# A change to a kernel

A Trainium2 kernel in Tile for eight cores. Each change is traced through the code before it is run; then its result is given, and at the end why.

## The inputs

From the reference program:

~~~python
D_MODEL = 1024
BATCH = 1
SEQ = 1024
DEPTH = 1
N_MEM = 256
DN_HEADS = 4
DN_HEAD_DIM = 128
DN_CONV = 4
DN_CHUNK = 64
SA_HEADS = 4
SA_HEAD_DIM = 64
SA_KV_RANK = 128
IDX_HEADS = 8
IDX_DIM = 64
IDX_TOPK_MAX = 256
QBLOCK = 128
MEM_HEADS = 4
MEM_HEAD_DIM = 64
DN_WIDTH = DN_HEADS * DN_HEAD_DIM
SA_WIDTH = SA_HEADS * SA_HEAD_DIM
MEM_WIDTH = MEM_HEADS * MEM_HEAD_DIM
MIX_WIDTH = DN_WIDTH + SA_WIDTH + MEM_WIDTH
IN_SPLITS = (
    DN_WIDTH, DN_WIDTH, DN_WIDTH, DN_WIDTH, DN_HEADS, DN_HEADS,
    SA_WIDTH, SA_KV_RANK, SA_WIDTH, IDX_HEADS * IDX_DIM, IDX_DIM, IDX_HEADS,
    MEM_WIDTH, MEM_WIDTH,
)
IN_WIDTH = sum(IN_SPLITS)
DEEPNORM_ALPHA = (2.0 * DEPTH) ** 0.25
DEEPNORM_BETA = (8.0 * DEPTH) ** -0.25
LN_EPS = 1e-5
RMS_EPS = 1e-6
kernel_name = 'hybrid_deltanet_dsa_memory_deepnorm'
_drawn_inputs = setup_float32
def setup_float32(seed: int = 0) -> dict:
    key = jax.random.key(0)
    ks = jax.random.split(key, 14)
    nrm = jax.random.normal
    x = nrm(ks[0], (BATCH, SEQ, D_MODEL), jnp.float32)
    mem = nrm(ks[1], (BATCH, N_MEM, D_MODEL), jnp.float32)
    w_in = nrm(ks[2], (DEPTH, D_MODEL, IN_WIDTH), jnp.float32) * D_MODEL ** -0.5
    v0 = 2 * DN_WIDTH
    w_in = w_in.at[:, :, v0:v0 + DN_WIDTH].multiply(DEEPNORM_BETA)
    conv_w = nrm(ks[3], (DEPTH, DN_CONV, 3 * DN_WIDTH), jnp.float32) * DN_CONV ** -0.5
    dn_a_log = jnp.log(jax.random.uniform(ks[4], (DEPTH, DN_HEADS), jnp.float32, 1.0, 16.0))
    dt = jnp.exp(jax.random.uniform(ks[5], (DEPTH, DN_HEADS), jnp.float32,
                                    float(np.log(1e-3)), float(np.log(1e-1))))
    dn_dt_bias = dt + jnp.log(-jnp.expm1(-dt))
    dn_norm_w = 1.0 + 0.02 * nrm(ks[6], (DEPTH, DN_HEAD_DIM), jnp.float32)
    kv_norm_w = 1.0 + 0.02 * nrm(ks[7], (DEPTH, SA_KV_RANK), jnp.float32)
    w_uk = nrm(ks[8], (DEPTH, SA_HEADS, SA_KV_RANK, SA_HEAD_DIM), jnp.float32) * SA_KV_RANK ** -0.5
    w_uv = nrm(ks[9], (DEPTH, SA_HEADS, SA_KV_RANK, SA_HEAD_DIM), jnp.float32) * (SA_KV_RANK ** -0.5 * DEEPNORM_BETA)
    w_mem_kv = nrm(ks[10], (DEPTH, D_MODEL, 2 * MEM_WIDTH), jnp.float32) * D_MODEL ** -0.5
    w_mem_kv = w_mem_kv.at[:, :, MEM_WIDTH:].multiply(DEEPNORM_BETA)
    w_out = nrm(ks[11], (DEPTH, MIX_WIDTH, D_MODEL), jnp.float32) * (MIX_WIDTH ** -0.5 * DEEPNORM_BETA)
    ln_g = 1.0 + 0.02 * nrm(ks[12], (DEPTH, D_MODEL), jnp.float32)
    ln_b = 0.02 * nrm(ks[13], (DEPTH, D_MODEL), jnp.float32)
    return {'x': x, 'mem': mem, 'w_in': w_in, 'conv_w': conv_w, 'dn_a_log': dn_a_log,
            'dn_dt_bias': dn_dt_bias, 'dn_norm_w': dn_norm_w, 'kv_norm_w': kv_norm_w,
            'w_uk': w_uk, 'w_uv': w_uv, 'w_mem_kv': w_mem_kv, 'w_out': w_out,
            'ln_g': ln_g, 'ln_b': ln_b}
def setup_float32(seed=0):
    import zlib
    import numpy as np
    out = dict(_drawn_inputs(seed))
    spreads = {}
    factors = {'mem': 6.608,
     'dn_a_log': 2.915,
     'dn_norm_w': 59.472,
     'kv_norm_w': 26.665,
     'w_uk': 2.796,
     'w_mem_kv': 5.886,
     'ln_g': 8.359,
     'ln_b': 7.939}
    for name, (base, spread) in spreads.items():
        noise = np.random.default_rng([zlib.crc32(name.encode()), seed]).standard_normal(out[name].shape)
        drawn = base * np.exp(spread * noise) if base else spread * noise
        out[name] = __import__('jax').numpy.asarray(drawn.astype(out[name].dtype))
    for name, factor in factors.items():
        out[name] = (out[name] * factor).astype(out[name].dtype)
    return out
def setup_inputs():
    return {k: jnp.asarray(v).astype(jnp.bfloat16) for k, v in setup_float32(0).items()}
~~~

## The kernel

This version passes the check below. Parts that the changes do not touch are left out, as marked.

~~~python
import math
import ml_dtypes
import numpy as np
import concourse.bass as bass
from concourse import mybir
from concourse.libnrt import PhysicalAddress, get_dma_mask_from_physical, logical_to_physical_core_id
F32 = mybir.dt.float32
BF = mybir.dt.bfloat16
FP16 = mybir.dt.float16
A = mybir.AluOpType
AF = mybir.ActivationFunctionType
AX = mybir.AxisListType
GROUPS = [list(range(8))]
ALPHA = 2.0 ** 0.25
NIT = 11
BIS_MID = 3.0
SHIFT = 2.0 ** -10
COARSE = range(1, 9)
def input_shard_spec():
    return {}
def _consts():
    i = np.arange(128)
# ... lines 23 to 61 left out
def kernel(tc, ins, outs):
    nc = tc.nc
    V, S, G, T = nc.vector, nc.scalar, nc.gpsimd, nc.tensor
# ... lines 65 to 76 left out
    def mm(tile, out_ap, lhsT, rhs, start=True, stop=True):
        ins_ = T.matmul(out_ap, lhsT=lhsT, rhs=rhs, start=start, stop=stop)
        _chain(tile, ins_)
        return ins_
    def tr(tile, out_ap, in_ap, ident):
        ins_ = T.transpose(out_ap, in_ap, ident)
        _chain(tile, ins_)
        return ins_
    NOSYNC = mybir.DependencyInfo(mybir.DependencyClass.NoSync, mybir.DependencyReason.DATA)
    SYNC = mybir.DependencyInfo(mybir.DependencyClass.Sync, mybir.DependencyReason.DATA)
    def after(a, b, kind=NOSYNC):
        tc.add_manual_dep(a.ins, b.ins.name, kind, reason="order")
    phase = {"pre": None, "members": []}
    def new_phase(name):
        pre = S.preload_act_table_set(name)
        for m in phase["members"]:
            after(pre, m)
        phase["pre"], phase["members"] = pre, []
    def act(out_ap, in_ap, func, **kw):
        ins_ = S.activation(out_ap, in_ap, func, **kw)
        if func in (AF.Ln, AF.Tanh):
            after(ins_, phase["pre"])
            phase["members"].append(ins_)
        return ins_
    def _chain(tile, ins_):
        prev = last.get(id(tile))
        if prev is not None:
            tc.add_manual_dep(
                ins_.ins, prev[1].ins.name,
                mybir.DependencyInfo(mybir.DependencyClass.NoSync, mybir.DependencyReason.DATA),
                reason="order in bank",
            )
        last[id(tile)] = (tile, ins_)
    with tc.sbuf_pool(name="sb", bufs=1) as sb, tc.psum_pool(name="pp", bufs=1) as pp:
        def st(shape, dt, name):
            return sb.tile(shape, dt, name=name)
        def ps(dt=F32, cols=None):
            cols = cols or (512 if dt == F32 else 1024)
            return pp.tile([128, cols], dt, name="ps", tag="ps", bufs=3)
        def qs(dt=F32):
            return pp.tile([128, 512 if dt == F32 else 1024], dt, name="qs", tag="qs", bufs=1)
        def big():
            return pp.tile([128, 1024], F32, name="big", tag="big", bufs=1)
# ... lines 120 to 124 left out
        xo = st([128, 1024], BF, "xo")
        xh = sb.tile([128, 4, 1024], BF, name="xh", tag="B8a", bufs=1)
# ... lines 127 to 133 left out
        wqi = sb.tile([128, 8, 512], BF, name="wqi", tag="B8b", bufs=1)
        nc.sync.dma_start(wqi[:], win[:, :, 2696:3208])
        mem = sb.tile([128, 2, 1024], BF, name="mem", tag="B4m", bufs=1)
# ... lines 137 to 168 left out
        with tc.manual_schedule(engines={mybir.EngineType.PE, mybir.EngineType.DVE, mybir.EngineType.Activation}):
# ... lines 170 to 182 left out
            with tc.collective(replica_groups=GROUPS, shared_outs=[allk[:]], sems=1, stream="ag1") as cc:
# ... lines 184 to 186 left out
                after(i_tick, i_payk, SYNC)
                cc.wait_inc(cc.sems[0], 16, acquire=[allk[:]])
            wcol = st([128, 8], F32, "wcol")
            p = ps()
# ... lines 191 to 204 left out
            memT = sb.tile([128, 8, 256], BF, name="memT", tag="B4c", bufs=1)
            def mem_t(t):
                p = ps(BF) if t else qs(BF)
                for kt in range(8):
                    tr(p, p[:, kt * 128 : kt * 128 + 128], mem[:, t, kt * 128 : kt * 128 + 128], ident)
                V.tensor_copy(memT[:, :, t * 128 : t * 128 + 128], p[:].rearrange("p (a b) -> p a b", a=8))
            late = []
            def ld(out_ap, in_ap):
                i_ = nc.sync.dma_start(out_ap, in_ap)
                late.append(i_)
                after(i_, i_tick, SYNC)
                if len(late) > 1:
                    after(i_, late[-2])
            ld(xh[:, 2:4, :], xhv[:, 2:4, :])
            ld(xhalo[:], x[0, bass.ds(half * 509, 3), :])
            wdn = sb.tile([128, 8, 4, 128], BF, name="wdn", tag="B8c", bufs=1)
            def load_wdn(b):
                ld(wdn[:, :, b, :], w_in[0][:, bass.ds(h * 128 + 512 * b, 128)].rearrange("(kt p) n -> p kt n", p=128))
            load_wdn(1)
            ld(wbq[:], win[:, :, 2048:2312])
            load_wdn(0)
            wc = st([128, 8, 128], BF, "wc")
            ld(wc[:], win[:, :, 2312:2440])
            cmk = sb.tile([128, 1024], BF, name="cmk", tag="B2c", bufs=1)
            ld(cmk[:], d_cm[bass.ds(pid, 1), :, :].rearrange("o p c -> p (o c)"))
            ld(cb[:, 256:1152], d_cb[:, 256:1152])
            load_wdn(2)
            load_wdn(3)
            ld(mem[:], ins["mem"][0].rearrange("(t p) c -> p t c", p=128))
            wqz = st([128, 8, 2, 64], BF, "wqz")
            wkv = st([128, 8, 2, 64], BF, "wkv")
            for b in range(2):
                ld(wqz[:, :, b, :], w_in[0][:, bass.ds(h * 64 + 3280 + 256 * b, 64)].rearrange("(kt p) n -> p kt n", p=128))
            wzs = st([128, 8, 256], BF, "wzs")
            ld(wzs[:], win[:, :, 2440:2696])
            for b in range(2):
                ld(wkv[:, :, b, :], ins["w_mem_kv"][0][:, bass.ds(h * 64 + 256 * b, 64)].rearrange("(kt p) n -> p kt n", p=128))
            wuk = st([128, 4, 64], BF, "wuk")
            wuv = st([128, 4, 64], BF, "wuv")
            ld(wuk[:], ins["w_uk"][0].rearrange("h r d -> r h d"))
            ld(wuv[:], ins["w_uv"][0].rearrange("h r d -> r h d"))
            k2 = st([128, 1536], BF, "k2")
            G.memset(k2[:], 0.0)
            ld(k2[0:2, :], d_k2[:])
            ld(k2[64:66, :], d_k2[:])
            wo = st([128, 6, 1024], BF, "wo")
            ld(wo[:], ins["w_out"][0, 0:768, :].rearrange("(kt p) n -> p kt n", p=128))
            wom = sb.tile([128, 4, 1024], BF, name="wom", tag="B8a", bufs=1)
            ld(wom[64:128, :, :], ins["w_out"][0, 768:1024, :].rearrange("(kt p) n -> p kt n", p=64))
            xTh = [sb.tile([128, 4, 512], BF, name="xT%d" % e, tag="B4x%d" % e, bufs=1) for e in range(2)]
            def xt(kt, sl=slice(0, 512)):
                return xTh[kt // 4][:, kt % 4, sl]
            xhT = st([128, 8, 4], BF, "xhT")
            wb2 = st([128, 8, 2], BF, "wb2")
            def x_part(t):
                for e in range(2):
                    p = ps(BF)
                    for kt in range(4):
                        tr(p, p[:, kt * 128 : kt * 128 + 128], xh[:, t, (4 * e + kt) * 128 : (4 * e + kt) * 128 + 128], ident)
                    (S.copy if e else V.tensor_copy)(xTh[e][:, :, t * 128 : t * 128 + 128], p[:, 0:512].rearrange("p (a b) -> p a b", a=4))
            def x_halo():
                p = ps(BF)
                for kt in range(8):
                    tr(p, p[:, kt * 4 : kt * 4 + 3], xhalo[:, kt * 128 : kt * 128 + 128], ident[0:3, 0:3])
                V.tensor_copy(xhT[:, :, 0:3], p[:, 0:32].rearrange("p (a b) -> p a b", a=8)[:, :, 0:3])
# ... lines 270 to 272 left out
            def gate_mm():
                gp = gt["p"] = ps()
                for n in range(4):
                    for kt in range(8):
                        mm(gp, gp[:, 2 * n : 2 * n + 2], xt(kt, slice(n * 128, n * 128 + 128)), wb2[:, kt, :], kt == 0, kt == 7)
                graw = gt["raw"] = st([128, 4, 2], F32, "graw")
                S.copy(graw[:], gp[:, 0:8].rearrange("p (a b) -> p a b", a=4))
# ... lines 280 to 284 left out
            def gate_tanh():
                act(g4[:, 0, :], gt["raw"][:, :, 0:1].rearrange("p a o -> p (a o)"), AF.Tanh, scale=0.5)
                G.tensor_scalar(btok[:], g4[:, 0, :], 1.0, 0.5, op0=A.add, op1=A.mult)
            beta = st([128, 512], BF, "beta")
            def gate_beta():
                p = ps()
                for n in range(4):
                    mm(p, p[:, n * 128 : n * 128 + 128], btok[:, n : n + 1].to_broadcast([128, 128]), ident)
                S.copy(beta[:], p[:])
            ga = g4[:, 5, :]
            def hs_prep():
                V.tensor_copy(hs[:, 0:3], hsc[:, 0:3])
                act(nA[:], hs[:, 1:2], AF.Exp)
                V.tensor_scalar(nwh[:], hs[:, 2:3], 0.5, None, op0=A.mult)
            def gate_soft():
                araw = gt["raw"][:, :, 1:2].rearrange("p a o -> p (a o)")
                act(g4[:, 1, :], araw, AF.Abs, bias=hs[:, 0:1])
                act(g4[:, 2, :], g4[:, 1, :], AF.Exp, scale=-1.0)
                act(g4[:, 3, :], g4[:, 2, :], AF.Ln, bias=col(2))
                G.tensor_scalar(g4[:, 4, :], araw, hs[:, 0:1], 0.0, op0=A.add, op1=A.max)
                G.tensor_tensor(g4[:, 4, :], g4[:, 4, :], g4[:, 3, :], op=A.add)
                G.tensor_scalar(ga, g4[:, 4, :], nA[:], -1.0, op0=A.mult, op1=A.mult)
            gcol = st([128, 4], F32, "gcol")
            E = st([128, 512], BF, "E")
# ... lines 309 to 312 left out
            def gate_cum():
                pcum = ps()
                mm(pcum, pcum[:, 0:4], triu, ga)
                S.copy(gcol[:], pcum[:, 0:4])
                grep = gt["rep"] = ps()
                for n in range(4):
                    mm(grep, grep[:, n * 128 : n * 128 + 128], g4[:, 5, n : n + 1].to_broadcast([128, 128]), triu)
            def gate_dec():
                grep = gt["rep"]
                dif = sb.tile([128, 512], F32, name="dif", tag="T2", bufs=6)
# ... lines 323 to 338 left out
            kqp = {}
            def kq_proj(b, part=None):
                if part in (None, 0):
                    kqp[b] = ps()
                p = kqp[b]
                for kt in range(8) if part is None else range(4 * part, 4 * part + 4):
                    mm(p, p[:], wdn[:, kt, b, :], xt(kt), kt == 0, kt == 7)
                if part in (None, 1):
                    S.copy(hp[:, b, 3:515], p[:])
            def kq_halo(bs, ring=ps):
                p = ring()
                for b in bs:
                    for kt in range(8):
                        mm(p, p[:, 4 * b : 4 * b + 3], wdn[:, kt, b, :], xhT[:, kt, 0:3], kt == 0, kt == 7)
                n0, n1 = bs[0], bs[-1] + 1
                src = p[:, 4 * n0 : 4 * n1].rearrange("p (a b) -> p a b", b=4)[:, :, 0:3]
                if n0 == 2:
                    S.activation(hp[:, n0:n1, 0:3], src, AF.Copy, scale=halfc)
                else:
                    V.tensor_scalar(hp[:, n0:n1, 0:3], src, halfc, None, op0=A.mult)
            cvp, cth = {}, {}
            def kq_conv_mm(b):
                py = cvp[b] = ps()
                for j in range(4):
                    mm(py, py[:], cd[:, b * 4 + j, :], hp[:, b, j : j + 512], j == 0, j == 3)
            def kq_conv_th(b):
                th = cth[b] = sb.tile([128, 512], F32, name="th", tag="T2", bufs=6)
                act(th[:], cvp[b][:], AF.Tanh, scale=0.5)
            def kq_x2(b):
                x2[b] = st([128, 512], BF, "x2%d" % b)
                V.scalar_tensor_tensor(x2[b][:], cth[b][:], 1.0, cvp[b][:], op0=A.add, op1=A.mult)
            sc = big()
            rls = {}
            def S_(i):
                j, c = i // 2, i % 2
                p = pa.tile([128, 512], F32, name="lg", tag="lg%d" % (i % 3), bufs=1) if i % 3 else qs()
                T.matmul(p[:].rearrange("p (a b) -> p a b", a=4), lhsT=qiT[j % 2][:, j // 2, :], rhs=allk[:, 4 * c : 4 * c + 4, :], start=True, stop=True)
                rl = rls[i] = sb.tile([128, 512], FP16, name="rl", tag="rl", bufs=4)
                if c == 0:
                    S.activation(rl[:], p[:], AF.Relu)
                else:
                    V.tensor_scalar(rl[:], p[:], 0.0, None, op0=A.max)
            def A_(i):
                j, c = i // 2, i % 2
                T.matmul(sc[:, 512 * c : 512 * c + 512], lhsT=dgs[:, j, :], rhs=rls[i][:], start=j == 0, stop=j == 7)
            xn = {}
            pn = {}
            def rstd(key, sq, mul, add):
                p = ps()
                for n in range(4):
                    mm(p, p[:, n : n + 1], sq[:, n * 128 : n * 128 + 128], ones[:, 0:1])
                r4 = st([128, 4], F32, "r4%s" % key)
                rb4 = pn[key] = st([128, 4], BF, "rb4%s" % key)
                if key == "o":
                    act(r4[:], p[:, 0:4], AF.Identity, scale=mul, bias=col(3))
                else:
                    V.tensor_scalar(r4[:], p[:, 0:4], mul, add, op0=A.mult, op1=A.add)
                G.tensor_tensor(rb4[:], r4[:], col(6).to_broadcast([128, 4]), op=A.pow)
            def rep_row(rb4):
                p = ps()
                for n in range(4):
                    mm(p, p[:, n * 128 : n * 128 + 128], rb4[:, n : n + 1].to_broadcast([128, 128]), ident)
                return p
            def norm_a(b):
                sq = sb.tile([128, 512], BF, name="sq", tag="sq", bufs=2)
                V.tensor_tensor(sq[:], x2[b][:], x2[b][:], op=A.mult)
                if b == 1:
                    rstd(b, sq, 1.0, 4e-6)
                else:
                    rstd(b, sq, 128.0, 128 * 4e-6)
            def norm_b(b):
                p = rep_row(pn[b])
                xn[b] = st([128, 512], BF, "xn%d" % b)
                if b == 0:
                    rp = sb.tile([128, 512], BF, name="sq", tag="sq", bufs=2)
                    S.copy(rp[:], p[:])
                    G.tensor_tensor(xn[b][:], x2[b][:], rp[:], op=A.mult)
                    return
                V.tensor_tensor(xn[b][:], x2[b][:], p[:], op=A.mult)
            ckp = {}
            css = st([128, 4], F32, "css")
            cj = st([128, 128], F32, "cj")
            def ck_a():
                pc_ = ckp[0] = qs()
                for kt in range(8):
                    mm(pc_, pc_[:, 0:128], xoT[:, kt, :], wc[:, kt, :], kt == 0, kt == 7)
                S.activation(cj[:], pc_[:, 0:128], AF.Square, scale=128.0 ** -0.5, accum_out=css[:, 0:1])
                G.tensor_scalar(css[:, 1:2], css[:, 0:1], 1e-6, None, op0=A.add)
                G.tensor_tensor(css[:, 2:3], css[:, 1:2], col(6), op=A.pow)
            def ck_b():
                pc_ = ckp[0]
                V.scalar_tensor_tensor(pay1[:, 128:256], pc_[:, 0:128], css[:, 2:3], kvw[:], op0=A.mult, op1=A.mult)
                pct = qs(FP16)
                tr(pct, pct[:, 0:128], pay1[:, 128:256], ident16[:])
                S.copy(pay1[:, 0:128], pct[:, 0:128])
                with tc.collective(replica_groups=GROUPS, shared_outs=[all1[:]], sems=1, stream="ag1c") as cc:
                    cc.remote_dma_broadcast_einops(all1[:], pay1[:], remote_sem=cc.sems[0], repeat="R p f -> S p R f")
                    cc.wait_inc(cc.sems[0], 16, acquire=[all1[:]])
            x_part(0)
            x_part(1)
# ... lines 439 to 454 left out
            gate_soft()
            new_phase("exp_and_others")
            A_(4)
            S_(6)
# ... lines 459 to 485 left out
            LT = st([128, 512], BF, "LT")
# ... lines 487 to 490 left out
            X = st([128, 512], BF, "X0")
            XT = st([128, 512], BF, "XT0")
# ... lines 493 to 500 left out
            def mask_l(lv):
                Lss[lv] = sb.tile([128, 512], BF, name="Ls", tag="Ls", bufs=6)
                (V if lv < 3 else G).tensor_tensor(v4(Lss[lv]), v4(LT), b4(lmask[lv]), op=A.mult)
# ... lines 504 to 516 left out
            def inv_a(lv, g):
                p = ps()
                for n in range(2):
                    mm(p, p[:, c2[n]], Lss[lv][:, csl[2 * g + n]], Xg[g][:, c2[n]])
                P1 = P1s[g] = sb.tile([128, 256], BF, name="P1", tag="P1%d" % g, bufs=2)
                S.activation(P1[:], p[:, 0:256], AF.Copy, scale=-1.0)
            def inv_b(lv, g):
# ... lines 524 to 528 left out
                if lv < 6:
# ... lines 530 to 533 left out
                    XX = sb.tile([128, 512], BF, name="XX", tag="Xq%d" % g, bufs=2)
# ... lines 535 to 566 left out
            def big1():
                return pb.tile([128, 1024], F32, name="big1", tag="big1", bufs=1)
# ... lines 569 to 573 left out
            scs = sb.tile([128, 1024], F32, name="scs", tag="B4a", bufs=1)
            V.scalar_tensor_tensor(scs[:], sc[:], rB, cmk[:], op0=A.mult, op1=A.add)
            sch = sb.tile([128, 1024], FP16, name="sch", tag="B2d", bufs=1)
# ... lines 577 to 581 left out
            cjk = sb.tile([128, 1024], BF, name="cjk", tag="cjk", bufs=1)
            def bisect(k):
                m_ = mid[:, k : k + 1]
                w_ = 2.0 ** -k
                V.tensor_scalar(cjk[:], (sch if k in COARSE else scs)[:], m_, 0.0, op0=A.is_ge, op1=A.add, accum_out=cnt[:, k : k + 1])
                V.tensor_scalar(uu[:, k : k + 1], cnt[:, k : k + 1], 255.5, w_, op0=A.is_ge, op1=A.mult)
                V.scalar_tensor_tensor(mid[:, k + 1 : k + 2], uu[:, k : k + 1], -w_ / 2 + SHIFT * ((k + 1 in COARSE) - (k in COARSE)), m_, op0=A.add, op1=A.add)
            ngm = sb.tile([128, 1024], BF, name="ngm", tag="B2b", bufs=1)
            def bisect_end():
# ... lines 591 to 597 left out
                cand = sb.tile([128, 1024], F32, name="cand", tag="B4e", bufs=1)
# ... lines 599 to 612 left out
            U = st([128, 512], BF, "U")
            NT = st([128, 512], BF, "NT")
            Qp = st([128, 512], BF, "Qp")
            def f_conv(js):
                for j in js:
                    mm(pv, pv[:, 512:1024], cd[:, 8 + j, :], hp[:, 2, j : j + 512], j == 0, j == 3)
            def f_vact():
                S.activation(vraw[:], pv[:, 512:1024], AF.Copy, scale=0.5)
                th = sb.tile([128, 512], F32, name="th", tag="T2", bufs=6)
                act(th[:], vraw[:], AF.Tanh)
                G.tensor_scalar(th[:], th[:], 1.0, None, op0=A.add)
                G.tensor_tensor(x2[2][:], th[:], vraw[:], op=A.mult)
                G.tensor_tensor(vbT[:], x2[2][:], beta[:], op=A.mult)
            def f_v(ks):
                for kt in ks:
                    mm(pv, pv[:, 0:512], wdn[:, kt, 2, :], xt(kt), kt == 0, kt == 7)
            def f_z(ks):
                for kt in ks:
                    mm(bz, bz[:, 0:512], wdn[:, kt, 3, :], xt(kt), kt == 0, kt == 7)
            def f_km():
                for kt in range(8):
                    mm(bz, bz[0:64, 512:768], wkv[:, kt, 0, :], memT[:, kt, :], kt == 0, kt == 7)
            def f_vm(t):
                for kt in range(8):
                    mm(bz, bz[:, 768 + 64 * t : 832 + 64 * t], memT[:, kt, t * 128 : t * 128 + 128], wkv[:, kt, 1, :], kt == 0, kt == 7)
            def f_qz(ks):
                for kt in ks:
                    mm(pr, pr[:, 0:512], wqz[:, kt, :, :].rearrange("p a b -> p (a b)"), xt(kt), kt == 0, kt == 7)
            def f_zs(ks):
                for kt in ks:
                    mm(pzs, pzs[:, 0:256], xoT[:, kt, :], wzs[:, kt, :], kt == 0, kt == 7)
# ... lines 644 to 676 left out
            gdf = sb.tile([128, 512], F32, name="gdf", tag="T2", bufs=6)
# ... lines 678 to 698 left out
            zraw = st([128, 512], BF, "zraw")
            ptk = qs(BF)
            for n in range(4):
                tr(ptk, ptk[:, csl[n]], kbe[:, csl[n]], ident)
# ... lines 703 to 705 left out
            for n in range(4):
                S.activation(kd[:, csl[n]], ptk[:, 512 + n * 128 : 640 + n * 128], AF.Copy, scale=gdec[:, n : n + 1])
            XT = XTend
            bisect(5)
# ... lines 710 to 713 left out
            for n in range(4):
                mm(p, p[:, csl[n]], XT[:, csl[n]], Bk[:, csl[n]])
            S.activation(Wn[:], p[:], AF.Copy, scale=-1.0)
            f_z(range(4))
            pbv = ps()
            for n in range(4):
                mm(pbv, pbv[:, csl[n]], vbT[:, csl[n]], ident, True, False)
                mm(pbv, pbv[:, csl[n]], x2[2][:, csl[n]], ident, False, True)
            S.copy(Bv[:], pbv[:])
            pqs = qs()
            for blk in range(2):
                for kt in range(8):
                    mm(pqs, pqs[:, blk * 128 : blk * 128 + 128], wbq[:, kt, 8 + blk * 128 : 136 + blk * 128], xoT[:, kt, :], kt == 0, kt == 7)
            qsT = st([128, 256], FP16, "qsT")
            S.activation(qsT[:], pqs[:, 0:256], AF.Copy, scale=0.125)
            p = ps()
            for n in range(4):
                mm(p, p[:, csl[n]], Wn[:, csl[n]], kd[:, csl[n]])
            S.copy(NT[:], p[:])
            p = ps()
            for n in range(4):
                mm(p, p[:, csl[n]], XT[:, csl[n]], Bv[:, csl[n]])
            S.copy(U[:], p[:])
            f_z(range(4, 8))
            kmT = st([64, 256], FP16, "kmT")
            vmt = st([128, 2, 64], FP16, "vmt")
            AT = st([128, 512], BF, "AT")
            qab = st([128, 512], FP16, "qab")
            bisect(7)
            bisect(8)
            aw = [sb.tile([128, 2, 8, 256], BF, name="allo%d" % c, tag="B8b" if c == 0 else "B8c", bufs=1) for c in range(2)]
            for c in range(2):
                after(G.memset(aw[c][:].rearrange("p a b c -> p (a b c)").bitcast(F32), 0.0), i_x22)
            allo = [aw[c // 2][:, c % 2] for c in range(4)]
            ast = st([128, 12], F32, "ast")
            PQh = [sb.tile([128, 2, 1024], FP16, name="PQ", tag="B4x0", bufs=1)]
            PQ = [
                sb.tile([128, 1024], FP16, name="PQa", tag="B2d", bufs=1)[:],
                None,
                PQh[0][:, 0, :],
                PQh[0][:, 1, :],
            ]
            lat = st([128, 512], FP16, "lat")
            sp_, pt_t, tp_, sm_, tb_ = {}, {}, {}, {}, {}
            def at_s(hh, halves=(0, 1)):
                if halves[0] == 0:
                    sp_[hh] = big1() if hh % 2 == 0 else big()
                p = sp_[hh]
                for c in halves:
                    cs = slice(512 * c, 512 * c + 512)
                    mm(p, p[:, cs].rearrange("p (a b) -> p a b", a=4), qab[:, hh * 128 : hh * 128 + 128], all1[:, 4 * c : 4 * c + 4, 0:128], True, False)
                for c in halves:
                    cs = slice(512 * c, 512 * c + 512)
                    rs = slice(64 * c, 64 * c + 64)
                    mm(p, p[:, cs], k2[rs, 1024 + hh * 128 : 1152 + hh * 128], k2[rs, cs], False, True)
            def at_max(hh):
                sm = sm_[hh] = sb.tile([128, 1024], F32, name="sm", tag="B4e" if hh % 2 else "B4a", bufs=1)
                V.tensor_tensor_reduce(sm[:], sp_[hh][:], ngm[:], -1.0, 3e38, A.add, A.min, ast[:, hh : hh + 1])
            def at_exp(hh):
                act(PQ[hh], sm_[hh][:], AF.Exp, scale=-1.0, bias=ast[:, hh : hh + 1], accum_out=ast[:, 4 + hh : 5 + hh])
            def at_t(hh, ring=None):
                if ring:
                    b_ = tb_[hh] = ring()
                    p = tp_[hh] = [b_[:, 0:512], b_[:, 512:1024]]
                else:
                    b_, p = None, [ps(), ps()]
                    tp_[hh] = [p[0][:], p[1][:]]
                for r in range(8):
                    mm(b_ or p[r // 4], p[r // 4][:, (r % 4) * 128 : (r % 4) * 128 + 128], PQ[hh][:, r * 128 : r * 128 + 128], ident16[:])
            def at_cp(hh, eng=None):
                p = tp_[hh]
                PT = pt_t[hh] = sb.tile([128, 1024], FP16, name="PT", tag="PT", bufs=2)
                if eng:
                    eng(PT[:], tb_[hh][:])
                    return
                S.copy(PT[:, 0:512], p[0])
                V.tensor_copy(PT[:, 512:1024], p[1])
            def at_l(hh):
                for r in range(8):
                    mm(plat, plat[:, hh * 128 : hh * 128 + 128], all1[:, r, 128:256], pt_t[hh][:, r * 128 : r * 128 + 128], r == 0, r == 7)
            def at_lc(hh):
                S.activation(lat[:, hh * 128 : hh * 128 + 128], plat[:, hh * 128 : hh * 128 + 128], AF.Copy, scale=1.0 / 64)
            pmq = st([128, 4, 256], FP16, "pmq")
            pmT = st([128, 2, 512], FP16, "pmT")
            pms = {}
            def ma_s(u):
                p = pms[u] = qs() if u else ps()
                for t in range(2):
                    mm(p, p[:, t * 256 : t * 256 + 256], qm[0:64, (2 * u + t) * 128 : (2 * u + t) * 128 + 128], kmT[:])
            def ma_m(u):
                V.tensor_reduce(mst[:, 2 * u : 2 * u + 2], pms[u][:].rearrange("p (a b) -> p a b", a=2), axis=AX.X, op=A.max, negate=True)
            def ma_e(u):
                for t in (2 * u, 2 * u + 1):
                    act(pmq[:, t, :], pms[u][:, (t % 2) * 256 : (t % 2) * 256 + 256], AF.Exp, bias=mst[:, t : t + 1], accum_out=mst[:, 4 + t : 5 + t])
            dgm = dgs[:, 0:4, :]
            def ma_n():
                V.reciprocal(mst[:, 8:12], mst[:, 4:8])
                for t in range(4):
                    V.tensor_scalar(dgm[:, t, :], ident16[:], mst[:, 8 + t : 9 + t], 4.0, op0=A.mult, op1=A.mult)
            def ma_t(u):
                p = ps()
                for t in range(4):
                    mm(p, p[:, t * 128 : t * 128 + 128], pmq[:, t, u * 128 : u * 128 + 128], dgm[:, t, :])
                V.tensor_copy(pmT[:, u, :], p[:])
            states = [st([128, 256], BF, "sp0")]
            G.memset(states[0][:, 0:128], 0.0)
            G.tensor_copy(states[0][:, 128:256], ident)
            def scan(n):
                w_ = 256 if n < 3 else 128
                cur = states[-1]
                p = ps()
                mm(p, p[:, 0:w_], gdg[:, n, :], cur[:, 0:w_], True, False)
                mm(p, p[:, 0:w_], gdl[:, n, :], cur[:, 0:w_], False, False)
                mm(p, p[:, 0:w_], NT[:, csl[n]], cur[:, 0:w_], False, False)
                mm(p, p[:, 0:128], kd[:, csl[n]], U[:, csl[n]], False, True)
                nb = st([128, 256], BF, "sp%d" % (n + 1))
                S.copy(nb[:, 0:w_], p[:, 0:w_])
                states.append(nb)
# ... lines 832 to 836 left out
            pat = ps()
            for n in range(4):
                mm(pat, pat[:, csl[n]], knT[:, csl[n]], qnT[:, csl[n]])
            Ar = sb.tile([128, 512], BF, name="sq", tag="sq", bufs=2)
            scan(1)
            S.copy(Ar[:], pat[:])
            G.tensor_tensor(AT[:], Ar[:], E[:], op=A.mult)
            S.copy(zraw[:], bz[:, 0:512])
            bisect(9)
            scan(2)
            at_s(0)
            S.copy(kmT[:], bz[0:64, 512:768])
            S.copy(vmt[:], bz[:, 768:896].rearrange("p (a b) -> p a b", a=2))
            scan(3)
            all2 = st([128, 8, 128], BF, "all2")
            with tc.collective(replica_groups=GROUPS, shared_outs=[all2[:]], sems=1, stream="ag2") as cc:
                cc.remote_dma_broadcast_einops(all2[:], states[4][:, 0:128], remote_sem=cc.sems[0], repeat="R p f -> S p R f")
                cc.wait_inc(cc.sems[0], 16, acquire=[all2[:]])
            at_s(1)
            bisect(10)
            PQ[1] = sb.tile([128, 1024], FP16, name="PQb", tag="cjk", bufs=1)[:]
            th = sb.tile([128, 512], F32, name="th", tag="T2", bufs=6)
            act(th[:], zraw[:], AF.Tanh, scale=0.5)
            sz = st([128, 512], BF, "sz")
            G.tensor_scalar(th[:], th[:], 1.0, nwh[:], op0=A.add, op1=A.mult)
            G.tensor_tensor(sz[:], th[:], zraw[:], op=A.mult)
            pr = qs()
            pq = ps()
            for n in range(4):
                mm(pq, pq[:, csl[n]], ident, qgT[:, csl[n]], True, False)
                mm(pq, pq[:, csl[n]], Wn[:, csl[n]], AT[:, csl[n]], False, True)
            bisect_end()
            at_max(0)
# ... lines 870 to 875 left out
            S0b = st([128, 128], BF, "S0b")
            V.tensor_scalar(S0b[:], all2[:, bass.ds(h * 2, 1), :].rearrange("p o f -> p (o f)"), halfc, None, op0=A.mult)
            pgm = ps()
            for n in range(4):
# ... lines 880 to 885 left out
            at_max(3)
            r8 = st([128, 768], FP16, "r8")
            qm = r8
            S.activation(r8[:, 0:512], pr[:, 0:512], AF.Copy, scale=0.125)
            at_exp(3)
            mst = st([128, 12], F32, "mst")
            po = ps()
            mm(po, po[:], states[0][:, 0:128], Qp[:], True, False)
            for n in range(4):
                mm(po, po[:, csl[n]], U[:, csl[n]], AT[:, csl[n]], False, False)
                if n:
                    mm(po, po[:, csl[n]], states[n][:, 0:128], Qp[:, csl[n]], False, False)
            mm(po, po[:], S0b[:], Gm[:], False, True)
            pay3 = st([128, 8, 64], BF, "pay3")
            all4 = st([128, 8, 64], BF, "all4")
            osq = st([128, 512], BF, "osq")
            ot = sb.tile([128, 512], F32, name="ot", tag="T2", bufs=6)
# ... lines 903 to 905 left out
            ma_s(1)
            ma_m(0)
            ma_m(1)
            at_t(0, big1)
            szm = st([128, 512], BF, "szm")
            th = sb.tile([128, 512], F32, name="th", tag="T2d", bufs=2)
            act(th[64:128, :], r8[64:128, 0:512], AF.Tanh, scale=4.0)
            rstd("o", osq, 1.0 / 128, 1e-6)
            ma_e(0)
            ma_e(1)
            at_cp(0, V.tensor_copy)
            V.scalar_tensor_tensor(szm[64:128, :], th[64:128, :], 1.0, r8[64:128, 0:512], op0=A.add, op1=A.mult)
            ma_n()
            at_t(1, big)
            at_cp(1, S.copy)
            pzs = ps()
            f_zs(range(8))
            S.activation(r8[:, 512:768], pzs[:, 0:256], AF.Copy, scale=0.125)
            por = rep_row(pn["o"])
            pay2 = st([128, 8, 64], BF, "pay2")
            all3 = st([128, 8, 64], BF, "all3")
            V.tensor_tensor(pay2[:].rearrange("p a b -> p (a b)"), ot[:], por[:], op=A.mult)
            with tc.collective(replica_groups=GROUPS, shared_outs=[all3[:]], sems=1, stream="a2a") as cc:
                cc.remote_dma_broadcast_einops(all3[:], pay2[:], remote_sem=cc.sems[0], rearrange="R p S f -> S p R f")
                cc.wait_inc(cc.sems[0], 16, acquire=[all3[:]])
            at_t(2, big1)
            ma_t(0)
            ma_t(1)
            szs = st([128, 256], BF, "szs")
            th2 = sb.tile([128, 512], F32, name="th", tag="T2d", bufs=2)
            act(th2[:, 0:256], r8[:, 512:768], AF.Tanh, scale=4.0)
            new_phase("natural_log_exp_and_others")
            G.tensor_scalar(th2[:, 0:256], th2[:, 0:256], 1.0, None, op0=A.add)
            G.tensor_tensor(szs[:], th2[:, 0:256], r8[:, 512:768], op=A.mult)
            plat = qs()
            at_l(0)
            at_cp(2, S.copy)
            pom = ps()
            for u in range(2):
                mm(pom, pom[64:128, :], vmt[:, u, :], pmT[:, u, :], u == 0, u == 1)
            V.tensor_tensor(pay3[64:128, :, :], pom[64:128, :].rearrange("p (a b) -> p a b", a=8), szm[64:128, :].rearrange("p (a b) -> p a b", a=8), op=A.mult)
            with tc.collective(replica_groups=GROUPS, shared_outs=[all4[64:128]], sems=1, stream="a2m") as cc:
                cc.remote_dma_broadcast_einops(all4[64:128], pay3[64:128], remote_sem=cc.sems[0], rearrange="R p S f -> S p R f")
                cc.wait_inc(cc.sems[0], 16, acquire=[all4[64:128]])
            at_t(3)
            at_l(1)
            at_cp(3)
            V.reciprocal(ast[:, 8:12], ast[:, 4:8])
            ztn = sb.tile([128, 256], F32, name="ztn", tag="T2d", bufs=2)
            V.tensor_tensor(ztn[:].rearrange("p (a b) -> p a b", a=4), szs[:].rearrange("p (a b) -> p a b", a=4), ast[:, 8:12].unsqueeze(2).to_broadcast([128, 4, 64]), op=A.mult)
            at_l(2)
            py = [big1(), big()]
            def f_py3(c):
                for hh in range(4):
                    mm(py[c], py[c][:, 0:512], all3[:, 2 * hh : 2 * hh + 2, :].rearrange("p a b -> p (a b)"), wo[:, hh, 512 * c : 512 * c + 512], hh == 0, False)
            def f_py4(c):
                for hh in range(4):
                    mm(py[c], py[c][:, 0:512], all4[64:128, 2 * hh : 2 * hh + 2, :].rearrange("p a b -> p (a b)"), wom[64:128, hh, 512 * c : 512 * c + 512], False, False)
            at_l(3)
            S.activation(lat[:], plat[:], AF.Copy, scale=1.0 / 64)
            osq_ = st([128, 256], BF, "osq_")
            p = qs()
            for hh in range(4):
                mm(p, p[:, hh * 64 : hh * 64 + 64], lat[:, hh * 128 : hh * 128 + 128], wuv[:, hh, :])
            f_py3(0)
            f_py3(1)
            V.scalar_tensor_tensor(osq_[:], p[:, 0:256], 256.0, ztn[:], op0=A.mult, op1=A.mult)
            osT = st([128, 256], BF, "osT")
            p = qs(BF)
            for e in range(2):
                tr(p, p[:, e * 128 : e * 128 + 128], osq_[:, e * 128 : e * 128 + 128], ident)
            S.copy(osT[:], p[:, 0:256])
            f_py4(0)
            f_py4(1)
            for c in range(2):
                cs = slice(512 * c, 512 * c + 512)
                for hp2 in range(2):
                    mm(py[c], py[c][:, 0:512], osT[:, hp2 * 128 : hp2 * 128 + 128], wo[:, 4 + hp2, cs], False, hp2 == 1)
            lngb = sb.tile([128, 2, 1024], BF, name="lngb", tag="B4c", bufs=1)
            lng, lnb = lngb[:, 0, :], lngb[:, 1, :]
            ld(lng, ins["ln_g"][0:1, :].to_broadcast([128, 1024]))
            ld(lnb, ins["ln_b"][0:1, :].to_broadcast([128, 1024]))
            pb_pool.__exit__(None, None, None)
        z = sb.tile([128, 1024], F32, name="z", tag="B4a", bufs=1)
        lnc = st([128, 16], F32, "lnc")
        lc = lambda i: lnc[:, i : i + 1]
        zj = sb.tile([128, 1024], BF, name="zj", tag="B2b", bufs=1)
        for c in range(2):
            cs = slice(512 * c, 512 * c + 512)
            V.scalar_tensor_tensor(z[:, cs], xo[:, cs], ALPHA, py[c][:, 0:512], op0=A.mult, op1=A.add, accum_out=lc(c))
            V.tensor_scalar(lc(2 + c), lc(c), -1.0 / 16384, None, op0=A.mult)
            S.activation(zj[:, cs], z[:, cs], AF.Square, scale=1.0 / 32, bias=lc(2 + c), accum_out=lc(4 + c))
        V.tensor_scalar(lc(6), lc(2), lc(3), 16.0, op0=A.add, op1=A.mult)
        G.tensor_tensor(lc(7), lc(2), lc(3), op=A.subtract)
        G.tensor_tensor(lc(8), lc(7), lc(7), op=A.mult)
        G.tensor_scalar(lc(9), lc(8), 256.0, 1e-5, op0=A.mult, op1=A.add)
        G.tensor_tensor(lc(10), lc(9), lc(4), op=A.add)
        act(lc(11), lc(5), AF.Ln, bias=lc(10))
        act(lc(12), lc(11), AF.Exp, scale=-0.5)
        z1 = sb.tile([128, 1024], F32, name="z1", tag="B4e", bufs=1)
        for c in range(2):
            cs = slice(512 * c, 512 * c + 512)
            V.scalar_tensor_tensor(z1[:, cs], z[:, cs], lc(6), lng[:, cs], op0=A.add, op1=A.mult)
        ov = out[0].rearrange("(a r f) c -> a f r c", a=2, r=8)
        zo = sb.tile([128, 1024], BF, name="zo", tag="B2c", bufs=1)
        for c in range(4):
            cs = slice(256 * c, 256 * c + 256)
            V.scalar_tensor_tensor(zo[:, cs], z1[:, cs], lc(12), lnb[:, cs], op0=A.mult, op1=A.add)
        with tc.collective(replica_groups=GROUPS, shared_outs=[aw[0][:], aw[1][:]], sems=4, stream="out") as cc:
            for arm in tc.SwitchCoreId([mybir.EngineType.Pool]):
                me = arm.logical % 8
# ... lines 1017 to 1021 left out
                if me == 0:
                    cc.wait_entry_barrier(synchronizes=[aw[0][:], aw[1][:]])
                for c in range(4):
                    if me:
                        cc.remote_dma(allo[c][:, me, :], zo[:, 256 * c : 256 * c + 256], remote_sem=cc.sems[c], pid=dst.pnc, routing_id=dst.rid, dma_engine_mask=masks[me])
                    else:
                        cc.wait_inc(cc.sems[c], total, acquire=[allo[c]])
        nc.sync.dma_start(ov[0][:, 0, :], zo[0:64, :])
        nc.scalar.dma_start(ov[1][:, 0, :], zo[64:128, :])
        for c in range(4):
            cs = slice(256 * c, 256 * c + 256)
            nc.sync.dma_start(ov[0][:, 1:8, cs], allo[c][0:64, 1:8, :])
            nc.scalar.dma_start(ov[1][:, 1:8, cs], allo[c][64:128, 1:8, :])
~~~

## The check

Each version is built for the chip and then run in the instruction-level simulator with its race detector on. The run must end, and the outputs must be finite and agree with the reference within bounds. A version can fail by a data race, a semaphore race, a deadlock, NaN or inf, wrong values, a read of memory that it has not written, or a refusal by the build. The simulator fills memory that was never written with NaN and refuses most reads of bytes that still belong to an earlier tile. Tile gives a tile its slot at its first write; tiles of one tag take their slots in the order in which the code first writes them, while other ready work may be reordered; a deadlock over slots is found when the kernel is built.

## Change 1, to the kernel above

~~~diff
--- before.py
+++ after.py
@@ -249,8 +249,8 @@
             ld(k2[64:66, :], d_k2[:])
             wo = st([128, 6, 1024], BF, "wo")
             ld(wo[:], ins["w_out"][0, 0:768, :].rearrange("(kt p) n -> p kt n", p=128))
-            wom = sb.tile([128, 4, 1024], BF, name="wom", tag="B8a", bufs=1)
-            ld(wom[64:128, :, :], ins["w_out"][0, 768:1024, :].rearrange("(kt p) n -> p kt n", p=64))
+            wom = sb.tile([128, 2, 1024], BF, name="wom", tag="B8a", bufs=1)
+            ld(wom[:], ins["w_out"][0, 768:1024, :].rearrange("(kt p) n -> p kt n", p=128))
             xTh = [sb.tile([128, 4, 512], BF, name="xT%d" % e, tag="B4x%d" % e, bufs=1) for e in range(2)]
             def xt(kt, sl=slice(0, 512)):
                 return xTh[kt // 4][:, kt % 4, sl]
@@ -417,7 +417,7 @@
                 V.tensor_tensor(xn[b][:], x2[b][:], p[:], op=A.mult)
             ckp = {}
             css = st([128, 4], F32, "css")
-            cj = st([128, 128], F32, "cj")
+            cj = st([128, 128], BF, "cj")
             def ck_a():
                 pc_ = ckp[0] = qs()
                 for kt in range(8):
@@ -736,7 +736,7 @@
             S.copy(U[:], p[:])
             f_z(range(4, 8))
             kmT = st([64, 256], FP16, "kmT")
-            vmt = st([128, 2, 64], FP16, "vmt")
+            vmt = st([128, 2, 2, 64], FP16, "vmt")
             AT = st([128, 512], BF, "AT")
             qab = st([128, 512], FP16, "qab")
             bisect(7)
@@ -814,7 +814,7 @@
                 p = ps()
                 for t in range(4):
                     mm(p, p[:, t * 128 : t * 128 + 128], pmq[:, t, u * 128 : u * 128 + 128], dgm[:, t, :])
-                V.tensor_copy(pmT[:, u, :], p[:])
+                (S.copy if u else V.tensor_copy)(pmT[:, u, :], p[:])
             states = [st([128, 256], BF, "sp0")]
             G.memset(states[0][:, 0:128], 0.0)
             G.tensor_copy(states[0][:, 128:256], ident)
@@ -846,7 +846,7 @@
             scan(2)
             at_s(0)
             S.copy(kmT[:], bz[0:64, 512:768])
-            S.copy(vmt[:], bz[:, 768:896].rearrange("p (a b) -> p a b", a=2))
+            S.copy(vmt[:], bz[:, 768:896].rearrange("p (a b) -> p a b", a=2).unsqueeze(2).to_broadcast([128, 2, 2, 64]))
             scan(3)
             all2 = st([128, 8, 128], BF, "all2")
             with tc.collective(replica_groups=GROUPS, shared_outs=[all2[:]], sems=1, stream="ag2") as cc:
@@ -915,12 +915,9 @@
             ma_e(1)
             at_cp(0, V.tensor_copy)
             V.scalar_tensor_tensor(szm[64:128, :], th[64:128, :], 1.0, r8[64:128, 0:512], op0=A.add, op1=A.mult)
-            ma_n()
+            nc.sync.dma_start(szm[0:64, :], szm[64:128, :])
             at_t(1, big)
             at_cp(1, S.copy)
-            pzs = ps()
-            f_zs(range(8))
-            S.activation(r8[:, 512:768], pzs[:, 0:256], AF.Copy, scale=0.125)
             por = rep_row(pn["o"])
             pay2 = st([128, 8, 64], BF, "pay2")
             all3 = st([128, 8, 64], BF, "all3")
@@ -928,55 +925,61 @@
             with tc.collective(replica_groups=GROUPS, shared_outs=[all3[:]], sems=1, stream="a2a") as cc:
                 cc.remote_dma_broadcast_einops(all3[:], pay2[:], remote_sem=cc.sems[0], rearrange="R p S f -> S p R f")
                 cc.wait_inc(cc.sems[0], 16, acquire=[all3[:]])
+            ma_n()
             at_t(2, big1)
+            at_cp(2, S.copy)
             ma_t(0)
             ma_t(1)
+            at_t(3, big)
+            plat = qs()
+            at_l(0)
+            at_cp(3, S.copy)
+            pzs = ps()
+            f_zs(range(8))
             szs = st([128, 256], BF, "szs")
             th2 = sb.tile([128, 512], F32, name="th", tag="T2d", bufs=2)
+            S.activation(r8[:, 512:768], pzs[:, 0:256], AF.Copy, scale=0.125)
             act(th2[:, 0:256], r8[:, 512:768], AF.Tanh, scale=4.0)
-            new_phase("natural_log_exp_and_others")
             G.tensor_scalar(th2[:, 0:256], th2[:, 0:256], 1.0, None, op0=A.add)
             G.tensor_tensor(szs[:], th2[:, 0:256], r8[:, 512:768], op=A.mult)
-            plat = qs()
-            at_l(0)
-            at_cp(2, S.copy)
             pom = ps()
             for u in range(2):
-                mm(pom, pom[64:128, :], vmt[:, u, :], pmT[:, u, :], u == 0, u == 1)
-            V.tensor_tensor(pay3[64:128, :, :], pom[64:128, :].rearrange("p (a b) -> p a b", a=8), szm[64:128, :].rearrange("p (a b) -> p a b", a=8), op=A.mult)
-            with tc.collective(replica_groups=GROUPS, shared_outs=[all4[64:128]], sems=1, stream="a2m") as cc:
-                cc.remote_dma_broadcast_einops(all4[64:128], pay3[64:128], remote_sem=cc.sems[0], rearrange="R p S f -> S p R f")
-                cc.wait_inc(cc.sems[0], 16, acquire=[all4[64:128]])
-            at_t(3)
-            at_l(1)
-            at_cp(3)
+                mm(pom, pom[:], vmt[:, u, :, :].rearrange("p a b -> p (a b)"), pmT[:, u, :], u == 0, u == 1)
+            V.tensor_tensor(pay3[:].rearrange("p a b -> p (a b)"), pom[:], szm[:], op=A.mult)
+            with tc.collective(replica_groups=GROUPS, shared_outs=[all4[:]], sems=1, stream="a2m") as cc:
+                cc.remote_dma_broadcast_einops(all4[:], pay3[:], remote_sem=cc.sems[0], rearrange="R p S f -> S p R f")
+                cc.wait_inc(cc.sems[0], 16, acquire=[all4[:]])
             V.reciprocal(ast[:, 8:12], ast[:, 4:8])
             ztn = sb.tile([128, 256], F32, name="ztn", tag="T2d", bufs=2)
             V.tensor_tensor(ztn[:].rearrange("p (a b) -> p a b", a=4), szs[:].rearrange("p (a b) -> p a b", a=4), ast[:, 8:12].unsqueeze(2).to_broadcast([128, 4, 64]), op=A.mult)
+            at_l(1)
             at_l(2)
+            at_l(3)
+            S.activation(lat[:], plat[:], AF.Copy, scale=1.0 / 64)
+            new_phase("natural_log_exp_and_others")
             py = [big1(), big()]
             def f_py3(c):
                 for hh in range(4):
                     mm(py[c], py[c][:, 0:512], all3[:, 2 * hh : 2 * hh + 2, :].rearrange("p a b -> p (a b)"), wo[:, hh, 512 * c : 512 * c + 512], hh == 0, False)
-            def f_py4(c):
-                for hh in range(4):
-                    mm(py[c], py[c][:, 0:512], all4[64:128, 2 * hh : 2 * hh + 2, :].rearrange("p a b -> p (a b)"), wom[64:128, hh, 512 * c : 512 * c + 512], False, False)
-            at_l(3)
-            S.activation(lat[:], plat[:], AF.Copy, scale=1.0 / 64)
+            def f_py4():
+                for u in range(4):
+                    for e in range(2):
+                        hh, c = 2 * (u // 2) + e, (u + e) % 2
+                        rs = slice(64 * e, 64 * e + 64)
+                        mm(py[c], py[c][:, 0:512], all4[rs, 2 * hh : 2 * hh + 2, :].rearrange("p a b -> p (a b)"), wom[rs, hh // 2, 512 * c : 512 * c + 512], False, False)
+            f_py3(0)
             osq_ = st([128, 256], BF, "osq_")
             p = qs()
             for hh in range(4):
                 mm(p, p[:, hh * 64 : hh * 64 + 64], lat[:, hh * 128 : hh * 128 + 128], wuv[:, hh, :])
-            f_py3(0)
             f_py3(1)
             V.scalar_tensor_tensor(osq_[:], p[:, 0:256], 256.0, ztn[:], op0=A.mult, op1=A.mult)
             osT = st([128, 256], BF, "osT")
             p = qs(BF)
             for e in range(2):
                 tr(p, p[:, e * 128 : e * 128 + 128], osq_[:, e * 128 : e * 128 + 128], ident)
-            S.copy(osT[:], p[:, 0:256])
-            f_py4(0)
-            f_py4(1)
+            V.tensor_copy(osT[:], p[:, 0:256])
+            f_py4()
             for c in range(2):
                 cs = slice(512 * c, 512 * c + 512)
                 for hp2 in range(2):
~~~

### Trace

1. The diff, in order.
- `wom` goes from [128,4,1024] to [128,2,1024] under tag B8a. Its load now fills 128 partitions.
- `cj` becomes bf16.
- `vmt` becomes [128,2,2,64], filled by a broadcast copy from `bz`.
- `ma_t(1)` evacuates on ScalarE.
- `szm[0:64]` is filled by a DMA from `szm[64:128]`.
- `ma_n` and the `pzs` block move later.
- `at_cp(2)` and `at_cp(3)` move ahead of `at_l(0)` and `at_l(1)`. `at_t(3)` uses `big`.
- `pom`, `pay3` and `all4` take 128 partitions.
- `new_phase` moves after `lat`.
- `f_py4` alternates between row halves and banks.
- `osT` is copied by VectorE.

2. `wom` indices. Element (p, kt) is row 768 + 128·kt + p of `w_out`. Head hh, dimension d is row 768 + 64·hh + d, so kt = hh//2 and p = 64·(hh%2) + d. In `f_py4`, `hh = 2 * (u // 2) + e` and `rs` starts at 64·e. For hh=3, e=1, kt=1, partitions 64 to 127 hold rows 960 to 1023. The index is right. The B8a slot was sized by `xh`, 8 KiB per partition, and `wom` needs 4 KiB.

3. `cj`. ScalarE computes in fp32, `accum_out=css[:, 0:1]` stays an fp32 tile, and no printed line reads `cj`. The norm is unchanged.

4. `vmt`. The PSUM view [128,2,64] becomes [128,2,1,64] and is broadcast to [128,2,2,64], matching the output. The step of 0 is on a source. ScalarE may read PSUM. The flattened lhsT is [128,128], so `pom` rows 0-63 and 64-127 hold the same product. The tile grows by 256 bytes.

5. Are all 128 rows of `szm` written before the `pay3` multiply? The STT writes rows 64-127, all 512 columns. `nc.sync.dma_start(szm[0:64, :], szm[64:128, :])` fills the rest; both ends are SBUF, the dtype is the same, and Tile generates the DMA waits. `pay3` is then full, and the collective sends `pay3[:]` into `all4[:]` of equal shape. Both halves of `all4` carry each head's data, so either row half may serve any head.

6. `PT` has bufs=2. PT0 and PT1 fill the slots, so `at_cp(2, S.copy)` needs the release by `at_l(0)`, which the code writes later. Does a cycle form? Before `at_l(0)` the PE queue has `at_t(2, big1)`, `ma_t(0)`, `ma_t(1)` and `at_t(3, big)`. `big1` is freed by `at_cp(0)` on VectorE and `big` by `at_cp(1)`, ahead of `at_cp(2)` on ScalarE. The two `ma_t` tiles need `ps` slots. Of the three, `ma_s(0)` is released by `ma_e(0)`, `rstd` by its Identity activation, and `por` by `pay2`. None of these waits for `at_cp(2)`. `plat = qs()` needs `pms[1]`, released by `ma_e(1)`. So `at_l(0)` runs, then `at_cp(2)`, then the `ma_t(1)` copy.

7. Next `at_cp(3)` needs PT1, read by `at_l(1)`. PE first does `f_zs` into `pzs`, then `pom`. The `pzs` evacuation is behind `at_cp(3)`, so `pzs` holds one `ps` slot. The two `ma_t` slots are freed by copies ahead of `at_cp(3)`, so `pom` gets one. Its input `pmT[:, 1]` comes from the same earlier copy. `at_l(1)` then runs and frees PT1. VectorE may stand at `ztn` waiting for `szs`, but `at_l(1)` needs nothing behind it. A late release is already relied on where `wom` takes the slot of `xh` before `x_part` is written. No cycle appears.

8. Other moved reads. `ma_n` still precedes `ma_t(0)`. `r8[:, 512:768]` is written just before its Tanh. T2d has two slots: `ztn` needs the first `th`, last read by the `szm` STT, earlier on VectorE. `new_phase` now follows the second Tanh, and the remaining printed Ln comes later. `osT` reads bf16 PSUM at offset 0 on VectorE, which is legal, into SBUF. `plat` is freed by `lat` before the next `qs()`.

9. `f_py4`, run by hand, as (head, rows, bank):
- u=0: (0, rows 0-63, py[0]), (1, rows 64-127, py[1])
- u=1: (0, rows 0-63, py[1]), (1, rows 64-127, py[0])
- u=2: (2, rows 0-63, py[0]), (3, rows 64-127, py[1])
- u=3: (2, rows 0-63, py[1]), (3, rows 64-127, py[0])

All eight pairs occur once. `f_py3` started both groups and `osT` closes them, so the accumulation flags are right.

10. Can two row tiles write one bank together? Inside a pair the banks differ. Across a pair they do not: (1, rows 64-127, py[1]) is followed at once by (0, rows 0-63, py[1]). Both outputs cover 128 partitions and 512 columns, so bank and all quadrants are common. The latter needs rows 0-63, busy only with (0, py[0]), which started before (1, py[1]). The Trainium skill's tensor-engine page puts concurrent row tiles about 4 ns apart, so the rows-64 matmul can still be writing as the rows-0 one begins.

11. What orders them? `_chain` adds `DependencyClass.NoSync`, which is queue order only. The Trainium skill's PSUM page says different row tiles may not access one bank at the same time, that software must synchronise them, and that such writes measured a collision error. MATMULs start and complete in program order, but that does not stop overlap between two row tiles. The same adjacency recurs from u=1 to u=2 on `py[0]` and from u=2 to u=3 on `py[1]`.

12. Does the earlier code have this pair? The old `f_py4` used rows 64-127 only. `at_s` puts rows 0-63 in bank 0 and rows 64-127 in bank 1, with full-height matmuls between calls, so those writes stay in separate banks. The new adjacency is not present there.

13. Weighing. Indices, slots, operands and values close. The unsynchronised row-tile writes to one bank in `f_py4` remain, at three transitions. Whether the race detector reports two PE writes is less certain than the hazard itself. The forecast is a bank conflict, with a pass as the near alternative.

Verdict before the run: it fails with a data race (chance of passing: 46 in 100).

### Result

The version failed with a data race.

~~~text
concourse.bass_interp.WorkerRaceCondition: Worker process crashed during simulation: 2 (exit code 1), 4 (exit code 1), 5 (exit code 1), 6 (exit code 1), 7 (exit code 1)
Worker 2 raised bass_rust.PsumBankConflict: PSUM bank conflict (core 1): PE WRITE(big_1401) and the earlier PE WRITE(big_1401) both use PSUM bank 3, partitions 0-31, and nothing orders them: the earlier instruction is PE instruction #1305 and engine PE is only synchronized with PE instructions through #1289. PSUM collision: two Tensor Engine matmuls from different row tiles (stationary operands at SBUF partitions 64 and 0, tiling mode 64x128) write the same PSUM bank quadrant (partitions 0-127 and 0-127) without ordering. The PE array runs different row tiles of one tiling mode concurrently; o [cut]
Prior Instruction I-1423 :  PE Matmult out=[dt.float32@big_1401_set:[[1024, 128], [1, 512]]] in=[dt.bfloat16@wom_282_set+131584:[[2048, 64], [1, 512]], dt.bfloat16@all4_1233_set+32896:[[512, 64], [1, 128]]] start_tensor_calc=False stop_tensor_calc=False tile_size=(64, 128) tile_position=(64, 0) ldweights=False  layer=timed_kernel
Current Instruction I-1424 :  PE Matmult out=[dt.float32@big_1401_set:[[1024, 128], [1, 512]]] in=[dt.bfloat16@wom_282_set+512:[[2048, 64], [1, 512]], dt.bfloat16@all4_1233_set:[[512, 64], [1, 128]]] start_tensor_calc=False stop_tensor_calc=False tile_size=(64, 128) tile_position=(0, 0) ldweights=False  layer=timed_kernel
Prior Instruction Traceback:
File "kernel.py", line 982, in kernel
f_py4()
File "kernel.py", line 969, in f_py4
mm(py[c], py[c][:, 0:512], all4[rs, 2 * hh : 2 * hh + 2, :].rearrange("p a b -> p (a b)"), wom[rs, hh // 2, 512 * c : 512 * c + 512], False, False)
File "kernel.py", line 78, in mm
ins_ = T.matmul(out_ap, lhsT=lhsT, rhs=rhs, start=start, stop=s
~~~

## Trying a fix

Steps 10 and 11 found it. Prior I-1423 is their (1, rows 64-127, `py[1]`), current I-1424 their (0, rows 0-63, `py[1]`): `big_1401`, bank 3, PE #1305, while PE is synchronized only through #1289. The explanatory sentence is cut after "concurrently; o".

~~~diff
--- before.py
+++ after.py
@@ -250,6 +250,7 @@
             wo = st([128, 6, 1024], BF, "wo")
             ld(wo[:], ins["w_out"][0, 0:768, :].rearrange("(kt p) n -> p kt n", p=128))
-            wom = sb.tile([128, 2, 1024], BF, name="wom", tag="B8a", bufs=1)
-            ld(wom[:], ins["w_out"][0, 768:1024, :].rearrange("(kt p) n -> p kt n", p=128))
+            wom = sb.tile([128, 4, 512], BF, name="wom", tag="B8a", bufs=1)
+            for c in range(2):
+                ld(wom[64 * c : 64 * c + 64, :, :], ins["w_out"][0, 768:1024, 512 * c : 512 * c + 512].rearrange("(kt p) n -> p kt n", p=64))
             xTh = [sb.tile([128, 4, 512], BF, name="xT%d" % e, tag="B4x%d" % e, bufs=1) for e in range(2)]
             def xt(kt, sl=slice(0, 512)):
@@ -963,9 +964,8 @@
                     mm(py[c], py[c][:, 0:512], all3[:, 2 * hh : 2 * hh + 2, :].rearrange("p a b -> p (a b)"), wo[:, hh, 512 * c : 512 * c + 512], hh == 0, False)
             def f_py4():
-                for u in range(4):
-                    for e in range(2):
-                        hh, c = 2 * (u // 2) + e, (u + e) % 2
-                        rs = slice(64 * e, 64 * e + 64)
-                        mm(py[c], py[c][:, 0:512], all4[rs, 2 * hh : 2 * hh + 2, :].rearrange("p a b -> p (a b)"), wom[rs, hh // 2, 512 * c : 512 * c + 512], False, False)
+                for hh in range(4):
+                    for c in range(2):
+                        rs = slice(64 * c, 64 * c + 64)
+                        mm(py[c], py[c][:, 0:512], all4[rs, 2 * hh : 2 * hh + 2, :].rearrange("p a b -> p (a b)"), wom[rs, hh, :], False, False)
             f_py3(0)
             osq_ = st([128, 256], BF, "osq_")
~~~

Rows 0-63 now hold output columns 0-511 for all four heads and write only `py[0]`; rows 64-127 hold the rest and write only `py[1]`. Both halves of `all4` carry every head, so the sums stay complete. `wom` still takes 4 KiB per partition. The new risks are one more load behind the release of `xh`, and a fault after `f_py4` that the stop hid. Neither looks likely; a pass is expected. Chance of passing: 88 in 100.

The patched version passed the check.

The pass confirms the cure: `py[0]` takes only rows 0-63 and `py[1]` only rows 64-127 in `f_py4`; the patched version was not run on a chip. No ordering edge is added, and neighbouring matmuls may still overlap. The single 128-partition `wom` load becomes two 64-partition loads, and the `hh // 2` packing goes. The smaller `wom` and the doubled `all4` stay. No other printed place needs mending.

## Why change 1 failed

The rule is on the Trainium skill's PSUM page: different row tiles may not write one bank quadrant at the same time, and software must order them. Queue order from a `NoSync` edge does not. Before the change `f_py4` used one row tile alone, rows 64-127.

The hazard is also one of the chip: that page measured error 1004 for such writes at 4 or more fp32 columns, and here there are 512. This kernel on a chip is not run.

The trace in hindsight. The forecast before the run was right: it named a bank conflict and gave a pass 46 in 100. Steps 10 and 11 decided it and hold, as does step 9's list, which gives three same-bank transitions between the row halves; the run stopped at the first.

The result settles step 13's doubt whether the detector reports two PE writes: it does. The patched version keeps the `PT` order, the `szm` DMA and the doubled `vmt`, so its build and run agree with steps 4 to 8. It replaces the `wom` layout, so its run does not test the index of step 2. No second fault showed.

To carry over. When matmuls are split into row halves so that they run together, list the writes to each PSUM bank across loop trips, not only inside one trip, and check that two row tiles of one tiling mode never write the same bank and quadrant with only queue order between them.
